# A change to a kernel

A Trainium2 kernel in Tile. Each change is traced through the code before it is run; then its result is given, and at the end why.

## The inputs

From the reference program:

~~~python
D_MODEL = 2048
BATCH = 1
SEQ = 512
DEPTH = 1
D_MIX = D_MODEL
GLA_WIDTH = D_MIX // 2
MLSTM_WIDTH = D_MIX - GLA_WIDTH
GLA_HEADS = 4
MLSTM_HEADS = 4
GLA_DV = GLA_WIDTH // GLA_HEADS
GLA_DK = GLA_DV // 2
MLSTM_DV = MLSTM_WIDTH // MLSTM_HEADS
MLSTM_DQK = MLSTM_DV // 2
GLA_QK = GLA_HEADS * GLA_DK
MLSTM_QK = MLSTM_HEADS * MLSTM_DQK
GLA_LOWRANK = 16
GLA_TAU = 16.0
CONV_WIDTH = 4
CHUNK = 64
D_FF = 4 * D_MODEL
ALPHA = (2.0 * DEPTH) ** 0.25
BETA = (8.0 * DEPTH) ** -0.25
LN_EPS = 1e-5
N_MOD = 6
SPLITS = (GLA_QK, GLA_QK, GLA_WIDTH, GLA_WIDTH, GLA_LOWRANK,
          MLSTM_QK, MLSTM_QK, MLSTM_WIDTH, MLSTM_WIDTH, MLSTM_HEADS, MLSTM_HEADS)
D_IN = sum(SPLITS)
kernel_name = "hybrid_gla_mlstm_deepnorm_adaln"
_first_inputs = setup_inputs
_narrow_inputs = setup_inputs
~~~

The reference program's inputs, by name, type and shape:

~~~text
x: float32 [1, 512, 2048]
c: float32 [1, 2048]
w_ada: float32 [1, 2048, 12288]
b_ada: float32 [1, 12288]
w_in: float32 [1, 2048, 6168]
gla_w_alpha_up: float32 [1, 16, 512]
gla_b_alpha: float32 [1, 512]
gla_norm_g: float32 [1, 1024]
mlstm_conv_w: float32 [1, 4, 1024]
mlstm_conv_b: float32 [1, 1024]
mlstm_b_i: float32 [1, 4]
mlstm_b_f: float32 [1, 4]
mlstm_norm_g: float32 [1, 1024]
w_out: float32 [1, 2048, 2048]
ln1_g: float32 [1, 2048]
ln1_b: float32 [1, 2048]
w_ff1: float32 [1, 2048, 8192]
w_ff2: float32 [1, 8192, 2048]
ln2_g: float32 [1, 2048]
ln2_b: float32 [1, 2048]
~~~

## The kernel

This version passes the check below. Parts that the changes do not touch are left out, as marked.

~~~python
import numpy as np
from contextlib import ExitStack
import concourse.bass as bass
import concourse.tile as tile
from concourse import mybir
from concourse.masks import make_identity
from concourse._compat import with_exitstack
F32 = mybir.dt.float32
F32R = mybir.dt.float32r
I32 = mybir.dt.int32
AF = mybir.ActivationFunctionType
ALU = mybir.AluOpType
PSUM = bass.MemoryType.PSUM
P = 128
S = 512
NT = S // P
D = 2048
KT = D // P
DFF = 4 * D
NH = 4
DV = 256
CB = 512
# ... lines 23 to 46 left out
def trunk_layer_kernel(
    ctx: ExitStack, tc: tile.TileContext,
    x, c, w_ada, b_ada, w_in, w_alpha, b_alpha, gla_g, conv_w, conv_b,
    b_i, b_f, ml_g, w_out, ln1_g, ln1_b, w_ff1, w_ff2, ln2_g, ln2_b, out,
):
    nc = tc.nc
    V, A, T, G = nc.vector, nc.scalar, nc.tensor, nc.gpsimd
    const = ctx.enter_context(tc.tile_pool(name="const", bufs=1))
    uy = ctx.enter_context(tc.tile_pool(name="uy", bufs=KT))
    strm = ctx.enter_context(tc.tile_pool(name="strm", bufs=3))
# ... lines 57 to 60 left out
    def mm_bank(name, shape=(P, CB)):
        turns["mm"].append(turns["mm"].pop(0))
        kind = turns["mm"][-1]
        return psum.tile(list(shape), F32, tag=kind, bufs=6 if kind == "mm" else 2, name=name)
# ... lines 65 to 69 left out
    G.memset(ones, 1.0)
    neghalf = const.tile([P, 16], F32, name="neghalf")
    G.memset(neghalf, -0.5)
# ... lines 73 to 78 left out
    def load_cols(name, parts):
        n = sum(r for _, r in parts)
        rt = side.tile([n, P], F32, tag="rawb", bufs=RING, name=name + "_r")
        at = 0
        for ap, r in parts:
            nc.sync.dma_start(rt[at:at + r, :], ap)
            at += r
# ... lines 86 to 97 left out
    def split(hi, lo, src, eng=None):
        A.copy(hi, src)
        (eng or V).tensor_tensor(lo, src, hi, ALU.subtract)
    def raw_unit(src, r0, c0, n, name, nt=2):
        raw = strm.tile([P, 2, CB], F32, tag="raw", bufs=3, name=name)
        nc.sync.dma_start(raw[:, :nt, :n],
                          src[r0:r0 + nt * P, c0:c0 + n].rearrange("(t p) c -> p t c", p=P))
        return raw
    def w_unit(src, r0, c0, n, name, eng=None, nt=2):
        raw = raw_unit(src, r0, c0, n, name + "r", nt)
        hi = strm.tile([P, 2, CB], F32R, tag="hi", name=name + "h")
        lo = strm.tile([P, 2, CB], F32R, tag="lo", name=name + "l")
        A.copy(hi[:, :nt, :n], raw[:, :nt, :n])
        pend.append(lambda: (eng or V).tensor_tensor(lo[:, :nt, :n], raw[:, :nt, :n],
                                                     hi[:, :nt, :n], ALU.subtract))
        if eng:
            settle()
        return hi, lo
    pend = []
    def settle():
        while pend:
            pend.pop(0)()
    def ring_b(name):
        return side.tile([P, DH], F32, tag="rawb", bufs=RING, name=name)
    def ada_load(v, k, h):
        raw, r0 = ring_b(f"wr{v}_{k}_{h}"), (v * KT + k) * P
        nc.sync.dma_start(raw, w_ada[r0:r0 + P, h * DH:(h + 1) * DH])
        return raw
    def ada_sum(raw, v, k, h):
        V.scalar_tensor_tensor(raw, raw, 1.0, csb[:, h * DH:(h + 1) * DH], ALU.mult, ALU.mult,
                               accum_out=msum[:, h, v * KT + k:v * KT + k + 1])
    def mod_cols(vs, k0, n):
        m, h0, h1, c_ = (t.rearrange("p (v k) -> p v k", k=KT)[:, vs, k0:k0 + n]
                         for t in (mod, msum[:, 0], msum[:, 1], cA))
        V.tensor_tensor(m, h0, h1, ALU.add)
# ... lines 133 to 135 left out
    def to_row(v, name):
# ... lines 137 to 139 left out
        A.copy(r, tp[:KT, :P])
# ... lines 141 to 144 left out
    def background():
# ... lines 146 to 148 left out
        for i, (v, k, h) in enumerate(todo):
            ada_sum(raws.pop(0), v, k, h)
            if i + RING - 1 < len(todo):
                raws.append(ada_load(*todo[i + RING - 1]))
            if (k, h) == (KT - 1, 1):
                mod_cols(slice(v, v + 1), 0, KT)
                if v in (G1, G2):
                    later.append((i + 2, lambda v=v: rowd.update({v: to_row(v, f"row{v}")})))
                if v == SH2:
                    flags.add("mods")
            while later and later[0][0] <= i:
                later.pop(0)[1]()
            yield
        while later:
            later.pop(0)[1]()
# ... lines 164 to 166 left out
    def uy_tiles(k, name):
        h = uy.tile([P, S], F32R, tag="h", name=f"{name}h{k}")
        l = uy.tile([P, S], F32R, tag="l", name=f"{name}l{k}")
# ... lines 170 to 183 left out
    def issue():
        if seq:
            ready.append(seq.pop(0)())
    def take():
        settle()
        issue()
        return ready.pop(0)
    def plan(src, c0, name, k0=0):
        for kp in range(k0 // 2, KT // 2):
            seq.append(lambda kp=kp: w_unit(src, kp * 2 * P, c0, CB, f"{name}w{kp}"))
    streams, credit, waits, flags = {}, {}, [], set()
    def advance(share):
# ... lines 196 to 199 left out
        for name, (gen, rate) in list(streams.items()):
# ... lines 201 to 208 left out
    def finish(name):
        for _ in streams.pop(name)[0]:
            pass
    jobs0 = []
    def job_stream():
        while True:
            if jobs0:
                jobs0.pop(0)()
            yield
    def flush_jobs():
        while jobs0:
            jobs0.pop(0)()
    def group(mm, name, act, step=None, js=range(4), k0=0):
        banks = {j: mm_bank(f"{name}b{j}") for j in js}
        for kp in range(k0 // 2, KT // 2):
            hi, lo = take()
            for j in js:
                for t in range(2):
                    mm(banks[j], hi, lo, t, j, 2 * kp + t, act, KT - 1, first=k0)
# ... lines 228 to 232 left out
    mix = tc.alloc_tile_pool(name="mix", bufs=1)
    def tt2k(name, shape=(P, S)):
        return mix.tile(list(shape), F32, tag="t", bufs=TB, name=name)
    def evac_qk(bank, name, scale=None, pad=0):
        o = mix.tile([P, 516], F32, tag="qk", bufs=8, name=name)
        if pad:
            G.memset(o[:, 0:pad], 0.0)
        if scale is None:
            A.copy(o[:, pad:pad + S], bank)
        else:
            A.activation(o[:, pad:pad + S], bank, AF.Copy, scale=scale)
        return o
    def v_tiles(name):
        vt = [mix.tile([P, NH, 258], F32, tag="v", bufs=NT, name=f"{name}{t}") for t in range(NT)]
        for t in vt:
            G.memset(t[:, :, 256:258], 1.0)
# ... lines 249 to 266 left out
        A.activation(uf, tp, AF.Identity, bias=modc(SH1, k), scale=modc(SC1, k))
        u_hi[k], u_lo[k] = uy_tiles(k, "u")
        split(u_hi[k], u_lo[k], uf)
    def ada_start(k0, nk):
        xb = y[1 + len(xbn) % 3].rearrange("p (t c) -> p t c", c=CB)
        nc.sync.dma_start(xb[:, :, :nk * P], xr[:, :, k0 * P:(k0 + nk) * P])
        xbn.append(k0)
        xbs.update((k0 + i, (xb, i)) for i in range(nk))
# ... lines 275 to 277 left out
        for i, u in enumerate(todo):
            ada_sum(raws.pop(0), *u)
            if i + RING - 1 < len(todo):
                raws.append(ada_load(*todo[i + RING - 1]))
            yield
        mod_cols(slice(SH1, SC1 + 1), k0, nk)
    wg = mix.tile([P, S], F32, tag="row", bufs=3, name="wg")
# ... lines 285 to 291 left out
    def split_gates():
        for i, w in enumerate(gate_w):
# ... lines 294 to 313 left out
    G.memset(maskbig, 0.0)
    G.affine_select(out=maskbig, in_=maskbig, pattern=[[1, P]], compare_op=ALU.is_ge,
# ... lines 316 to 318 left out
    G.affine_select(out=keepf, in_=ones, pattern=[[1, P]], compare_op=ALU.is_ge,
                    fill=0.0, base=0, channel_multiplier=-1)
    G.tensor_copy(keep, keepf)
    for i in range(2):
        sTb.append(const.tile([P, P], F32, name=f"sT{i}"))
        G.memset(sTb[i], 0.0)
    def partial(j):
        return y[j][:, CB:2 * CB]
    def front():
        for j in range(1, NT):
            A.copy(partial(j), y[0][:, (1, 0, 2, 3)[j] * CB:][:, :CB])
# ... lines 330 to 333 left out
    def y_room(i):
        return y[i // 2][:, 1024 + i % 2 * S:1024 + (i % 2 + 1) * S]
    def logs():
        gsum = mix.tile([P, S], F32, tag="row", bufs=3, name="gall")
        A.copy(gsum[:48], gbank[:48])
        glow = y_room(7)[:24]
        nc.sync.dma_start(glow, gsum[24:48])
        wal = ring_b("wal")[:16, :S]
        nc.sync.dma_start(wal, w_alpha)
        zg, zw = (mix.tile([80, S], F32R, tag="row", bufs=3, name=n) for n in ("zg", "zw"))
        G.memset(zg.bitcast(F32), 0.0)
        G.memset(zw.bitcast(F32), 0.0)
        for r in (0, 32):
            A.copy(zw[r:r + 16], wal)
        V.tensor_tensor(zw[64:80], wal, zw[0:16], ALU.subtract)
# ... lines 349 to 351 left out
        mi, mf = (tt2k(n, (NH, S)) for n in ("mi", "mf"))
        nc.sync.dma_start(mi, gsum[16:20])
        nc.sync.dma_start(mf, gsum[20:24])
        for r in (0, 64):
            A.copy(zg[r:r + 16], gsum[:16])
        V.tensor_tensor(zg[32:48], gsum[:16], zg[0:16], ALU.subtract)
# ... lines 358 to 370 left out
        pairs = list(zip(zs, es)) + [(mf, em)]
        for _, e in pairs:
            A.activation(e, e, AF.Exp, scale=-1.0)
        yield
        for _, e in pairs:
# ... lines 376 to 378 left out
        for z, e in pairs:
            V.scalar_tensor_tensor(z if z is mf else e, z, 0.0, e, ALU.min, ALU.subtract)
        cc.update(es=es, mi=mi, mf=mf)
        yield
    def ml_gates():
        mi, lf, gc = cc["mi"], cc["mf"], tt2k("gc", (NH, S))
# ... lines 385 to 387 left out
        V.tensor_tensor(mi, mi, gc, ALU.subtract)
        yield
        mrow, wrow = (tt2k(n, (NH, S)) for n in ("mrow", "wrow"))
# ... lines 391 to 404 left out
        A.activation(gc, gc, AF.Exp, scale=-1.0)
        yield
        tps = []
        for src, nm in ((mi, "a"), (gc, "e")):
            tps.append(aux_bank("tp" + nm))
            for n in range(NT):
                T.transpose(tps[-1][:, n * NH:(n + 1) * NH], src[:, n * P:n * P + P],
# ... lines 412 to 414 left out
        both = [mix.tile([36, S], F32R, tag="row", bufs=3, name=n) for n in ("mhl", "whl")]
        for o, r in zip(both, (mrow, wrow)):
            G.memset(o.bitcast(F32), 0.0)
            A.copy(o[0:NH], r)
        yield
        for o, r in zip(both, (mrow, wrow)):
            V.tensor_tensor(o[32:36], r, o[0:NH], ALU.subtract)
        self_ = tt2k("self", (36, S)).rearrange("p (h c) -> p h c", h=NH)
        G.memset(self_, 0.0)
        for r in (0, 32):
            for h in range(NH):
                G.affine_select(out=self_[r:r + NH, h, :], in_=ones[r:r + NH], pattern=[[0, P]],
                                compare_op=ALU.is_equal, fill=0.0, base=-h, channel_multiplier=1)
        sel = mix.tile([36, NH, P], F32R, tag="row", bufs=3, name="sel")
        A.copy(sel, self_)
        mrow, wrow = both
        mlg.update(mrow=mrow, wrow=wrow, sel=sel)
        yield
    def gla_prep(h, ops):
        e = cc["es"][h]
        q, k = gq[h][:, :S], gk[h][:, :S]
# ... lines 436 to 448 left out
        A.activation(k2, c64, AF.Exp, scale=-1.0 / TAU)
# ... lines 450 to 452 left out
        A.activation(q1, c64, AF.Exp, scale=1.0 / TAU)
# ... lines 454 to 462 left out
        A.activation(q4, c128, AF.Exp, scale=1.0 / TAU)
        A.copy(dec, q4[:, P - 1::P])
# ... lines 465 to 469 left out
    def gla_loop(h, q1, k2, k3, q4, k5, dec):
        st = mix.tile([P, 258], F32, tag="st", bufs=2, name=f"gS{h}")
        for n in range(NT):
# ... lines 473 to 484 left out
            if n < NT - 1:
                kn = mix.tile([P, P], F32, tag="kn", bufs=2, name=f"gkn{h}_{n}")
                A.copy(kn, kp[:, :P])
# ... lines 488 to 497 left out
            A.copy(yo, ob[:, :DV])
# ... lines 499 to 506 left out
        G.tensor_tensor(grs[:, h], gss[:, h], neghalf[:, :NT], ALU.pow)
    def gla():
# ... lines 509 to 511 left out
        for h in range(NH):
            flags.add(f"prep{h}")
            other = gla_prep(h + 1, ops[h + 1]) if h + 1 < NH else ml_gates()
            for n, _ in enumerate(gla_loop(h, *ops[h])):
# ... lines 516 to 523 left out
    blocks = [(sum(KBLOCKS[:i]), nk) for i, nk in enumerate(KBLOCKS)]
    def groups(i):
        return 5 if i < XBLOCKS else 4
    units = [(i, g, k) for i, (k0, nk) in enumerate(blocks) for g in range(groups(i))
             for k in range(k0, k0 + nk, 2)]
    def start_unit(n):
        if n >= len(units):
            issue()
        else:
            i, g, k = units[n]
            ready.append(w_unit(w_in, k * P, (GQ, GK, GV, GV + CB, MQ)[g], CB, f"sw{g}_{k}",
                                G, min(2, sum(blocks[i]) - k)))
    def start_evac(i, g, j, bank):
        if g < 2:
            if i == 0:
                gqk[g].append(evac_qk(bank, f"gqk{g}{j}"))
                return
            o, src = gqk[g][j][:, :S], bank
        elif g < 4:
            o, src = gv[j][:, 2 * (g - 2):2 * (g - 1), 0:DV], heads(bank)
        else:
            o, src = y[0][:, (1, 0, 2, 3)[j] * CB:][:, :CB], bank
        if i == 0:
            (V.tensor_copy if g == 3 else A.copy)(o, src)
        else:
            V.tensor_tensor(o, o, src, ALU.add)
# ... lines 550 to 553 left out
    for _ in gen:
# ... lines 555 to 557 left out
    for k, tp in enumerate(tps):
        u_tile(k, tp)
    for n, (i, g, k) in enumerate(units):
# ... lines 561 to 579 left out
        for _ in range(share):
# ... lines 581 to 590 left out
        hi, lo = ready.pop(0)
        for j in range(4):
            for t in range(min(2, k0 + nk - k)):
                (mm_N if g in (2, 3) else mm_T)(banks[j], hi, lo, t, j, k + t, act_u, k0 + nk - 1,
                                          first=k0)
            if nxt is None and n < len(units) - 1:
# ... lines 597 to 608 left out
    def conv(i):
        def taps(o, j, out):
            V.scalar_tensor_tensor(out, mqk[i][:, j:j + S], cvw_c[:, j * 8 + i:j * 8 + i + 1], o,
                                   ALU.mult, ALU.add)
        def first():
            o.append(tt2k(f"cv{i}"))
            V.tensor_scalar(o[0], mqk[i][:, 0:S], cvw_c[:, i:i + 1], cvb_c[:, i:i + 1],
                            ALU.mult, ALU.add)
            taps(o[0], 1, o[0])
        def second():
            taps(o[0], 2, o[0])
            taps(o[0], 3, mqk[i][:, 0:S])
# ... lines 621 to 634 left out
    for g in range(2):
# ... lines 636 to 640 left out
        for h in range(NH):
            waits.append((f"prep{h}", lambda i=g * NH + h, bank=banks[h]: qk_evac(i, bank)))
        rate("jobs", R_CONV)
    mv = []
    for g in range(2):
# ... lines 646 to 650 left out
        for tt in range(NT):
            A.copy(mv[tt][:, 2 * g:2 * g + 2, 0:DV], heads(banks[tt]))
    def mlstm_head(h):
# ... lines 654 to 660 left out
        A.copy(mbc, mb)
        q, k = mqk[h], mqk[NH + h][:, :S]
        wl = mix.tile([P, NT], F32, tag="wl", bufs=2, name=f"wl{h}")
        V.tensor_copy(wl, wb[:, P - 1::P])
        qw = tt2k(f"qw{h}")
        V.scalar_tensor_tensor(qw, q[:, :S], QSCALE, wb, ALU.mult, ALU.mult)
        yield
        wk = mix.tile([P, NT], F32, tag="wk", bufs=2, name=f"wk{h}")
        V.tensor_tensor(wk, acol[:, :, h], mbc[:, P - 1::P], ALU.subtract)
        A.activation(wk, wk, AF.Exp)
        wt = mbc
        for n in range(NT):
            sl = slice(n * P, n * P + P)
            V.scalar_tensor_tensor(wt[:, sl], mbc[:, sl], acol[:, n, h:h + 1], maskbig,
                                   ALU.subtract, ALU.max)
        yield
        A.activation(wt, wt, AF.Exp, scale=-1.0)
# ... lines 678 to 680 left out
        for n in range(NT):
# ... lines 682 to 711 left out
            elif n < NT - 1:
                V.scalar_tensor_tensor(st[:, :DV + 1], st[:, :DV + 1], wl[:, n:n + 1],
# ... lines 714 to 719 left out
        hr = mix.tile([P, NT], F32, tag="hr", bufs=2, name=f"hr{h}")
        V.tensor_scalar(hr, hmv[:, :, 1], EPS, None, ALU.add)
        G.tensor_tensor(hr, hr, neghalf[:, :NT], ALU.pow)
        yield
        for n in range(NT):
            yo = y[n][:, 1024 + h * DV:1024 + (h + 1) * DV]
            V.tensor_scalar(yo, yo, hmv[:, n, 0:1], hr[:, n:n + 1], ALU.subtract, ALU.mult)
# ... lines 727 to 743 left out
    def yT(k):
# ... lines 745 to 749 left out
        A.activation(y_hi[k], tp, AF.Copy, scale=gcol)
        V.scalar_tensor_tensor(y_lo[k], tp, gcol, y_hi[k], ALU.mult, ALU.subtract)
# ... lines 752 to 755 left out
    for i in range(2 * NH):
        A.activation(mqk[i][:, 0:S], mqk[i][:, 0:S], AF.Silu)
# ... lines 758 to 783 left out
    ff = tc.alloc_tile_pool(name="ff2", bufs=1)
    def layer_stats(st, name):
# ... lines 786 to 789 left out
        G.tensor_tensor(rs, rs, neghalf[:, :1], ALU.pow)
# ... lines 791 to 797 left out
    def blk(b):
        return slice(b * CB, (b + 1) * CB)
    def cols(ap):
        return ap.rearrange("p (b c) -> p b c", c=CB)
    def out_proj(b, tts):
        banks = group(mm_N, f"wo{b}_{tts[0]}", (y_hi, y_lo), js=tts)
        tmps = []
        for tt in tts:
            tmps.append(ff.tile([P, CB], F32, tag="tmp", bufs=4, name=f"ot{b}_{tt}"))
# ... lines 807 to 810 left out
        for tt, tmp in zip(tts, tmps):
            jobs0.append(lambda a=(tmp, z[:, b, tt], st[:, tt, b, :]): rest(*a))
    def z_load(b):
        nc.sync.dma_start(z[:, b], x[:, blk(b)].rearrange("(t p) c -> p t c", p=P))
    HB = 256
# ... lines 816 to 819 left out
    xd = hdram.tile([S, D], F32, name="xd")
    def norm1(half):
        tts = (2 * half, 2 * half + 1)
        while jobs0:
            jobs0.pop(0)()
# ... lines 825 to 827 left out
        for b in range(NCB):
            for t, (mu, rs) in zip(tts, stats):
                V.tensor_scalar(z[:, b, t], z[:, b, t], mu, rs, ALU.subtract, ALU.mult)
# ... lines 831 to 835 left out
        for k in range(KT + 3):
            if k < KT:
                tps[k] = aux_bank(f"zT{half}_{k}")
                for i, t in enumerate(tts):
                    T.transpose(tps[k][:, i * P:(i + 1) * P],
                                z[:, k // 4, t, k % 4 * P:(k % 4 + 1) * P], ident)
            if 0 <= k - 1 < KT:
                ufs[k - 1] = u2(half, k - 1, tps.pop(k - 1))
            if 0 <= k - 2 < KT:
                ua[half, k - 2] = u2_tile(half, k - 2)
                A.copy(ua[half, k - 2][:, 0], ufs[k - 2])
            if 0 <= k - 3 < KT:
                q = ua[half, k - 3]
                V.tensor_tensor(q[:, 1], ufs.pop(k - 3), q[:, 0], ALU.subtract)
# ... lines 850 to 853 left out
    def u2(half, k, tp):
# ... lines 855 to 869 left out
    for nb, n in ((0, 2), (1, 1)):
        for h in range(n):
            plan(w_ff1, nb * CB, f"f1_{nb}_{h}")
# ... lines 873 to 876 left out
    for b in range(NCB - 1):
        out_proj(b, list(range(NT)))
# ... lines 879 to 892 left out
    hd = [hdram.tile([CB, S], F32, name=f"hd{n}") for n in range(DFF // CB)]
    def uft(name):
        return pa21.tile([P, HB], F32, tag="uf", bufs=4, name=name)
    def store_h(nb, j, h):
        nc.sync.dma_start(hd[nb][j * P:(j + 2) * P, :].rearrange("(j p) t -> p j t", p=P),
                            h.rearrange("p (j t) -> p j t", j=2))
    def f1_units(halves, banks, first=None, ahead=None):
        for kp in range(KP):
            hi, lo = take()
# ... lines 902 to 908 left out
            for j in range(4):
                sl = slice(j * P, (j + 1) * P)
                for t in range(2):
                    for h in halves:
                        o = banks[j][:, h * HB:(h + 1) * HB]
                        q = ua[h, 2 * kp + t]
                        start = kp == 0 and t == 0 and h == halves[0]
                        last = kp == KP - 1 and t == 1 and h == halves[-1]
                        T.matmul(o, lhsT=hi[:, t, sl], rhs=q[:, 0], start=start, stop=False)
                        T.matmul(o, lhsT=hi[:, t, sl], rhs=q[:, 1], start=False, stop=False)
                        T.matmul(o, lhsT=lo[:, t, sl], rhs=q[:, 0], start=False, stop=last)
# ... lines 920 to 925 left out
    def scratch(what, at, n):
        turn[what] = (turn.get(what, -1) + 1) % n
        return zs_[at + turn[what]]
    def f1_relu(banks, later=None):
        hs = [scratch("h", 0, 4) for _ in range(2)]
        def on_v():
            for j in (1, 3):
                V.tensor_scalar(hs[j // 2][:, S:], banks[j], 0.0, None, ALU.max)
        for j in (0, 2):
            A.activation(hs[j // 2][:, :S], banks[j], AF.Relu)
        if later is None:
            on_v()
        else:
            later.append(on_v)
        return hs
    def f1_square(nb, hs):
        for i, h in enumerate(hs):
            A.activation(h, h, AF.Square)
            store_h(nb, 2 * i, h)
    def ln_rows(g_ap, b_ap, b, name, tag="raw"):
        if tag:
            gb = strm.tile([P, 2, CB], F32, tag=tag, bufs=3, name=name)
        else:
            gb = ff3.tile([P, 2, CB], F32, tag="b1", bufs=6, name=name)
        for i, ap in enumerate((g_ap, b_ap)):
            nc.sync.dma_start(gb[:, i, :], ap[0:1, blk(b)].broadcast_to([P, CB]))
# ... lines 952 to 954 left out
    def sums_add(i):
        r = scratch("sr", 4, 2).rearrange("p (j t) -> p j t", j=4)
        a11, a12, a21, a22 = (r[:, j] for j in range(4))
        for j, q in enumerate((ua[0, 2 * i], ua[0, 2 * i + 1], ua[1, 2 * i], ua[1, 2 * i + 1])):
            V.tensor_tensor(r[:, j], q[:, 0], q[:, 1], ALU.add)
        V.tensor_tensor(a22, a21, a22, ALU.subtract)
        V.tensor_tensor(a21, a21, a11, ALU.subtract)
        V.tensor_tensor(a11, a22, a11, ALU.subtract)
# ... lines 963 to 968 left out
        sumq.append(((s1, a22), (s3, a21), (s2, a11), (s4, a12)))
    def sums_hi():
        for q, a in sumq[0]:
            A.copy(q[:, 0], a)
    def sums_lo():
        if sumq:
            for q, a in sumq.pop(0):
                V.tensor_tensor(q[:, 1], a, q[:, 0], ALU.subtract)
# ... lines 977 to 981 left out
    def w_combos(raw, name, f_slot):
        b12, b11, b22, b21 = (raw[:, j * HB:(j + 1) * HB] for j in range(4))
        f = f_slot(name + "f")
        n1, t3, t2, t4 = (f[:, j * HB:(j + 1) * HB] for j in range(4))
        V.tensor_tensor(halves(f[:, :S]), halves(raw[:, HB:3 * HB]),
                        b12.unsqueeze(1).to_broadcast([P, 2, HB]), ALU.add)
        V.tensor_tensor(t2, b22, n1, ALU.add)
        V.tensor_tensor(t4, b21, t2, ALU.add)
        return f
    def halves(t):
        return t.rearrange("p (e t) -> p e t", e=2)
    def w_b(name):
        return (f1p.tile([P, 3 * HB], F32R, tag=g, bufs=3, name=name + g) for g in ("bh", "bl"))
    def w_t(name):
        return (flat(strm.tile([P, 2, CB], F32R, tag=g, name=name + g)) for g in ("hi", "lo"))
    def w_ops(bh, bl, th, tl):
        def op(h, l, j):
            return h[:, j * HB:(j + 1) * HB], l[:, j * HB:(j + 1) * HB]
        return {1: op(bh, bl, 0), 3: op(bh, bl, 1), 2: op(bh, bl, 2),
                5: op(th, tl, 0), 7: op(th, tl, 1), 6: op(th, tl, 2), 4: op(th, tl, 3)}
    def w_operands(src, r0, c0, name, between, f_slot):
        raw = flat(raw_unit(src, r0, c0, CB, name))
        bh, bl = w_b(name)
        th, tl = w_t(name)
        A.copy(bh, raw[:, HB:])
        f = w_combos(raw, name, f_slot)
        if between:
            between.pop(0)()
        A.copy(th, f)
        if between:
            between.pop(0)()
        V.tensor_tensor(bl, raw[:, HB:], bh, ALU.subtract)
        V.tensor_tensor(tl, f, th, ALU.subtract)
        return w_ops(bh, bl, th, tl)
    first = []
    def first_unit():
        raw = flat(raw_unit(w_ff1, 0, 2 * CB, CB, "f1_2_0"))
        th, tl = w_t("f1_2_0")
        f = w_combos(raw, "f1_2_0", f1_slot)
        split(th, tl, f)
        first.extend((raw, th, tl))
    def first_rest():
        raw, th, tl = first
        bh, bl = w_b("f1_2_0")
        split(bh, bl, raw[:, HB:])
        return w_ops(bh, bl, th, tl)
    banks = [mm_bank(f"f1b{j}") for j in range(4)]
    stream("norm", norm1(1), R_NORM[1])
    f1_units((0,), banks)
    finish("norm")
    f1_units((1,), banks, EARLY_SUMS - KP)
    f1_square(0, f1_relu(banks))
    banks = [mm_bank(f"f1c{j}") for j in range(4)]
    f1_units((0, 1), banks, EARLY_SUMS, first_unit)
    sums_lo()
    pa21.release()
    f1p = tc.alloc_tile_pool(name="f1p", bufs=1, side="right")
    ORDER = (1, 2, 3, 7, 5, 6, 4)
    PASS = (1, 2, 5, 7, 3, 6, 4)
    ENTER = (2, 1) * 4
    CP = 6
    begin = [sum(ENTER[:g]) for g in range(len(ENTER) + 1)]
    NF = begin[-1]
    group_of = [list(range(begin[g], begin[g + 1])) for g in range(len(ENTER))]
    runs = [[f for g in (r - 1, r) if 0 <= g < len(ENTER) for f in group_of[g]]
            for r in range(len(ENTER) + 1)]
    units = [("S", r, k, i) for r, fs in enumerate(runs) for k in range(7) for i in range(len(fs))]
    NU = len(units)
    for b in range(NCB):
        units += [("C", b, i, 0) for i in range(CP)]
    def at_pass(r, k):
        return units.index(("S", r, k, 0))
    jobs = {}
    def at(n, fn):
        jobs.setdefault(n, []).append(fn)
    def slot(g, name):
        if g in ("h", "l"):
            return uy.tile([P, S], F32R, tag=g, name=name)
        return ff3.tile([P, S], F32R, tag="s", bufs=16, name=name)
    lows = []
    def low_parts():
        while lows:
            lows.pop(0)()
    HOME = {"a": (0, "h"), "b": (3, "l"), "c": (3, "s")}
    fours, left = {}, {}
    def kind_of(f):
        g = [f in fs for fs in group_of].index(True)
        return "c" if g % 2 else "ab"[f - begin[g]]
    def fetch_four(f):
        raw = z[:, HOME[kind_of(f)][0]]
# ... lines 1072 to 1091 stand in the diff
            return strm.tile([P, 2, CB], F32, tag="raw", bufs=3, name=name)
        return ff3.tile([P, 2, CB], F32, tag=f"b{(r + j + 1) % 2}", bufs=6, name=name)
    def quarter_load(r, e, i, j):
        f, c0 = runs[r][e], (r + 1) % 2 * 2 * CB + (j - 1) * CB
        t = quarter_tile(r, i, j, f"w{r}_{f}_{i}{j}")
# ... lines 1097 to 1121 stand in the diff
        h, l = (slot(g, f"{name}{e}") for e, g in enumerate(tags))
# ... lines 1123 to 1130 stand in the diff
    def c_pair(i):
        hops[i] = h_operands(4 * NF + 2 * i, "hhll")
    def c_load(c):
        if c < NCB * CP:
            b, i = divmod(c, CP)
            craws[c] = raw_unit(w_ff2, (4 * NF + 2 * i) * P, b * CB, CB, f"f2_{b}_{i}")
    def w_plain(c):
# ... lines 1138 to 1144 stand in the diff
        if n < NU:
# ... lines 1146 to 1156 stand in the diff
            for k, w in enumerate(WHEN[kind_of(f)]):
                r, k_ = g - 1 + w // 7, w % 7
                if g == 0:
                    if k < (3 if kind_of(f) == "a" else 5):
                        continue
                    r, k_ = 0, k > 4
                todo.setdefault((r, k_), []).append(lambda f=f, k=k: left_operand(f, k))
# ... lines 1164 to 1173 stand in the diff
    R7, R8 = at_pass(len(runs) - 2, 0), at_pass(len(runs) - 1, 0)
# ... lines 1175 to 1182 stand in the diff
        if nb < DFF // CB:
            ahead.append(w_operands(w_ff1, i * 2 * P, nb * CB, f"f1_{nb}_{i}", waiting, f1_slot))
        else:
            prepare2(n - DFF // CB * KP)
    def beside_last(i):
        a, b = group_of[0]
        if i == 2:
            fetch_four(a)
# ... lines 1191 to 1202 stand in the diff
    ahead.append(first_rest())
    rest.pop()()
    prepare(2 * KP + 1)
    f1_square(1, hs)
    turns["mm"] = ["aux"] * 2 + ["mm"] * 6
    for nb in range(2, DFF // CB):
        pb = {m: mm_bank(f"fp{nb}_{m}", (P, 2, HB)) for m in ORDER}
        for i in range(KP):
            if (nb, i) == (DFF // CB - 1, 1):
                f1_places[:] = "f1b", 4, 2
            prepare(nb * KP + i + LOOK)
            ops = ahead.pop(0)
            for m in ORDER if (nb, i) != (2, 0) else ORDER[3:] + ORDER[:3]:
                (wh, wl), q = ops[m], us[i][m]
                for j in range(2):
                    o, sl = pb[m][:, j], slice(j * P, (j + 1) * P)
                    T.matmul(o, lhsT=wh[:, sl], rhs=q[:, 0], start=i == 0 and j == 0, stop=False)
                    T.matmul(o, lhsT=wh[:, sl], rhs=q[:, 1], start=False, stop=False)
                    T.matmul(o, lhsT=wl[:, sl], rhs=q[:, 0], start=False,
                             stop=i == KP - 1 and j == 1)
            if nb == DFF // CB - 1:
                beside_last(i)
        g1, g2 = (scratch("h", 0, 4) for _ in range(2))
        h1, h2 = (g.rearrange("p (j t) -> p j t", j=2) for g in (g1, g2))
        pu = scratch("pu", 4, 1).rearrange("p (e j t) -> p e j t", e=2, j=2)
# ... lines 1228 to 1238 stand in the diff
            ff3 = ctx.enter_context(tc.tile_pool(name="ff3", bufs=1))
            for i, j in ((2, 1), (1, 2), (2, 2)):
# ... lines 1241 to 1246 stand in the diff
        def relu(gs=(g2, g1)):
            for g in gs:
                A.activation(g, g, AF.Relu)
        def square(nb=nb, gs=(g2, g1)):
            for g, j in zip(gs, (0, 2)):
                A.activation(g, g, AF.Square)
                store_h(nb, j, g)
        waiting += [relu, square]
    def last_load(b, x2, t):
        if t % 2 == 0:
            x2.append(ff3.tile([P, 2, CB], F32, tag="b1", bufs=6, name=f"x2_{b}_{t}"))
        nc.sync.dma_start(x2[t // 2][:, t % 2], xd[t * P:(t + 1) * P, blk(b)])
    act, w2 = ([], []), {}
    def tail_h(i):
        for h, l in h_operands(tail + 2 * i, "ssss"):
            act[0].append(h)
            act[1].append(l)
    def tail_w(b, i):
        raw = raw_unit(w_ff2, (tail + 2 * i) * P, b * CB, CB, f"wl{b}_{i}")
        for t in range(2):
            V.tensor_tensor(raw[:, t, :], raw[:, t, :], g2b[b], ALU.mult)
        for t in range(2):
            w2[b, 2 * i + t] = h_split(raw[:, t, :], "hl", f"wl{b}_{i}_{t}_")
    def last_x2(x2, gb, t):
        x = x2[t // 2][:, t % 2]
        V.tensor_tensor(x, x, gb[:, 0, :], ALU.mult)
        V.tensor_tensor(x, x, gb[:, 1, :], ALU.add)
    def last_z(b, x2, t):
        zs = z[:, b, t]
        V.tensor_tensor(zs, zs, g2b[b], ALU.mult)
        V.scalar_tensor_tensor(zs, x2[t // 2][:, t % 2], ALPHA, zs, ALU.mult, ALU.add)
    def seven(pb, ops, f, m, first, last):
        (wh, wl), (qh, ql) = ops, left[f, m]
        for e in range(2):
            for j in range(2):
                sl = slice(e * HB + j * P, e * HB + (j + 1) * P)
                T.matmul(pb[j], lhsT=qh[:, sl], rhs=wh[:, e], start=first and e == 0, stop=False)
                T.matmul(pb[j], lhsT=qh[:, sl], rhs=wl[:, e], start=False, stop=False)
                T.matmul(pb[j], lhsT=ql[:, sl], rhs=wh[:, e], start=False, stop=last and e == 1)
    def plain(pb, ops, hq, first, last):
        hi, lo = ops
        for tt in range(NT):
            sl = slice(tt * P, (tt + 1) * P)
            for t in range(2):
                uh, ul = hq[t]
                T.matmul(pb[tt], lhsT=uh[:, sl], rhs=hi[:, t], start=first and t == 0, stop=False)
                T.matmul(pb[tt], lhsT=uh[:, sl], rhs=lo[:, t], start=False, stop=False)
                T.matmul(pb[tt], lhsT=ul[:, sl], rhs=hi[:, t], start=False, stop=last and t == 1)
    sums = [hdram.tile([P, 7 * 2 * CB], F32, name=f"sums{h}") for h in range(2)]
    begun, stages = set(), [4, 5, 2, 3]
    def evac(pb, r, k):
        if r == len(runs) - 1:
            stages[:] = [p if p > 3 else p + 4 for p in stages]
        stages.append(stages.pop(0))
        st_ = zs_[stages[-1]]
        for j in range(2):
            A.copy(st_[:, j * CB:(j + 1) * CB], pb[j])
        h = (r + 1) % 2
        o = sums[h][:, k * 2 * CB:(k + 1) * 2 * CB]
        if (h, k) in begun:
            G.dma_start(o, st_, accum_op=ALU.add)
        else:
            nc.sync.dma_start(o, st_)
        begun.add((h, k))
    def sums_load(h, j, q, k):
# ... lines 1312 to 1318 stand in the diff
        V.tensor_tensor(c11, p[1], p[2], ALU.add)
        V.tensor_tensor(p[6], p[1], p[6], ALU.add)
        yield
        V.tensor_tensor(p[7], p[6], p[7], ALU.subtract)
        V.tensor_tensor(p[6], p[6], p[5], ALU.subtract)
        V.tensor_tensor(c22, p[5], p[7], ALU.subtract)
        yield
# ... lines 1326 to 1332 stand in the diff
            at(NU + n0 + i, lambda a=(h, j, q, k): sums_load(*a))
        for i in range(3):
            at(NU + n1 + i, lambda steps=steps: next(steps))
    g2b = []
    for n, (kind, b, i, e) in enumerate(units):
        first = i == 0
        if kind == "S":
            first, last = e == 0, e == len(runs[b]) - 1
            if first:
                pb = [mm_bank(f"gp{n}_{t}") for t in range(2)]
        else:
            first, last = i == 0, i == CP - 1
        if first and kind == "C":
            pb = [mm_bank(f"gp{n}_{t}") for t in range(NT)]
            if b == 0:
                for i_ in range(NCB):
                    g2b.append(slot("s", f"g2b{i_}").bitcast(F32))
                    nc.sync.dma_start(g2b[i_], rowd[G2][0:1, blk(i_)].broadcast_to([P, CB]))
            x2, gb = [], []
            at(n, lambda b=b, gb=gb: gb.append(ln_rows(ln1_g, ln1_b, b, f"ln1r{b}", None)))
            for t in range(NT):
                at(n + 1 + t, lambda b=b, x2=x2, t=t: last_load(b, x2, t))
# ... lines 1355 to 1360 stand in the diff
                    at(n + 1 + 2 * i_, lambda i=i_: tail_w(0, i))
            if b == 3:
                for i_ in range(2, 7):
# ... lines 1364 to 1371 stand in the diff
            seven(pb, ahead.pop(0), runs[b][e], PASS[i], first, last)
            if last:
                evac(pb, b, i)
            continue
        plain(pb, ahead.pop(0), hops[i], first, last)
        if last:
            for tt in range(NT):
                V.tensor_tensor(z[:, b, tt], z[:, b, tt], pb[tt], ALU.add)
            for t in range(NT):
                at(n + 1 + t, lambda b=b, x2=x2, t=t: last_z(b, x2, t))
    tail_w(3, 1)
    for n in sorted(jobs):
        for fn in jobs.pop(n):
            fn()
    tot = zp.tile([P, NT, NCB], F32, name="tot")
    sqs = zp.tile([P, NT, NCB], F32, name="sqs")
    gbs = [ln_rows(ln2_g, ln2_b, b, f"ln2r{b}", "hi" if b < 2 else "lo") for b in range(NCB)]
    mus, rss, nms = [], [], []
    def column(tag, t):
        return zp.tile([P, 1], F32, tag=tag, bufs=4, name=f"l2{tag}{t}")
    def last_sum(t, b):
        bank, sl = mm_bank(f"fl{t}_{b}"), slice(t * P, (t + 1) * P)
        for k in range(4):
            wh, wl_ = w2[b, k]
            hh, hl = act[0][k][:, sl], act[1][k][:, sl]
            T.matmul(bank, lhsT=hh, rhs=wh, start=k == 0, stop=False)
            T.matmul(bank, lhsT=hh, rhs=wl_, start=False, stop=False)
            T.matmul(bank, lhsT=hl, rhs=wh, start=False, stop=k == 3)
        zs = z[:, b, t]
        if t < NT - 1:
            V.scalar_tensor_tensor(zs, bank, 1.0, zs, ALU.mult, ALU.add,
                                   accum_out=tot[:, t, b:b + 1])
        else:
            V.tensor_tensor(zs, zs, bank, ALU.add)
            V.bn_stats(st[:, t, b, :], zs)
    def last_mean(t):
        mu, nmu = column("lmu", t), column("lnmu", t)
        V.tensor_reduce(mu, tot[:, t], mybir.AxisListType.X, ALU.add)
        V.tensor_scalar(nmu, mu, -1.0 / D, None, ALU.mult)
        V.tensor_scalar(mu, mu, 1.0 / D, None, ALU.mult)
        for b in range(NCB):
            if b % 2 == 0:
                sq = ff3.tile([P, 2, CB], F32, tag="b1", bufs=6, name=f"sq{t}_{b}")
            A.activation(sq[:, b % 2], z[:, b, t], AF.Square, bias=nmu, accum_out=sqs[:, t, b:b + 1])
        mus.append(mu)
    def last_scale(t):
        if t < NT - 1:
            rs = column("lrs", t)
            V.tensor_reduce(rs, sqs[:, t], mybir.AxisListType.X, ALU.add)
            V.tensor_scalar(rs, rs, 1.0 / D, EPS, ALU.mult, ALU.add)
            G.tensor_tensor(rs, rs, neghalf[:, :1], ALU.pow)
        else:
            mu, rs = layer_stats(st[:, t], f"l2_{t}")
            mus.append(mu)
        rss.append(rs)
    def last_norm(t, bs):
        if t == len(nms):
            nms.append(column("lnm", t))
            V.tensor_scalar(nms[t], mus[t], rss[t], -1.0, ALU.mult, ALU.mult)
            for b in ON_A[t]:
                A.activation(z[:, b, t], z[:, b, t], AF.Identity, bias=nms[t], scale=rss[t])
        for b in bs:
            zs, g, a = z[:, b, t], gbs[b][:, 0, :], gbs[b][:, 1, :]
            if b not in ON_A[t]:
                V.scalar_tensor_tensor(zs, zs, mus[t], g, ALU.subtract, ALU.mult)
                V.scalar_tensor_tensor(zs, zs, rss[t], a, ALU.mult, ALU.add)
            else:
                V.tensor_tensor(zs, zs, g, ALU.mult)
                (V if (t, b) in ON_V else G).tensor_tensor(zs, zs, a, ALU.add)
            nc.sync.dma_start(out[t * P:(t + 1) * P, blk(b)], zs)
    for t in range(NT):
        for b in range(NCB):
            last_sum(t, b)
            if t < NT - 1 and b == NCB - 1:
                last_mean(t)
            step = b + (t == NT - 1)
            if t and step == 1:
                last_scale(t - 1)
            if t and step in (2, 3):
                last_norm(t - 1, (0, 1) if step == 2 else (2, 3))
# ... lines 1452 to 1454 left out
_INS = ["x", "c", "w_ada", "b_ada", "w_in", "gla_w_alpha_up", "gla_b_alpha", "gla_norm_g",
        "mlstm_conv_w", "mlstm_conv_b", "mlstm_b_i", "mlstm_b_f", "mlstm_norm_g", "w_out",
        "ln1_g", "ln1_b", "w_ff1", "w_ff2", "ln2_g", "ln2_b"]
_DROP = ("x", "w_ada", "w_in", "gla_w_alpha_up", "mlstm_conv_w", "w_out", "w_ff1", "w_ff2")
def kernel(**inputs):
# ... lines 1460 to 1464 left out
    for name in _INS:
# ... lines 1466 to 1472 left out
        args.append(nc.dram_tensor(f"in_{name}_dram", a.shape, mybir.dt.from_np(a.dtype),
                                   kind="ExternalInput").ap())
    args.append(nc.dram_tensor("out_0_dram", (S, D), F32, kind="ExternalOutput").ap())
# ... lines 1476 to 1478 left out
    return r.results[0]["out_0_dram"].reshape(1, S, D)
~~~

## The check

Each version is built for the chip and then run in the instruction-level simulator with its race detector on. The run must end, and the outputs must be finite and agree with the reference within bounds. A version can fail by a data race, a semaphore race, a deadlock, NaN or inf, wrong values, a read of memory that it has not written, or a refusal by the build. The simulator fills memory that was never written with NaN and refuses most reads of bytes that still belong to an earlier tile. Tile gives a tile its slot at its first write; tiles of one tag take their slots in the order in which the code first writes them, while other ready work may be reordered; a deadlock over slots is found when the kernel is built.

## Change 1, to the kernel above

~~~diff
--- before.py
+++ after.py
@@ -1072,20 +1072,29 @@
         nc.sync.dma_start(raw, hd[f].rearrange("(t p) c -> p t c", p=P))
         v = raw.rearrange("p (e t) (o c) -> p e t o c", t=2, o=2)
         fours[f] = {(1 + o, 1 + t): v[:, :, t, o] for t in range(2) for o in range(2)}
+    stage = {"high": [], "low": []}
     def left_operand(f, k):
         q, m = fours[f], PASS[k]
-        low_parts()
+        src = q[{1: (1, 1), 2: (1, 2), 5: (2, 1), 7: (1, 1), 3: (1, 2), 6: (1, 1), 4: (2, 2)}[m]]
+        def high():
+            h, l = (slot(HOME[kind_of(f)][1], f"a{f}_{m}{e}") for e in "hl")
+            A.copy(halves(h), src)
+            left[f, m] = h, l
+            stage["low"].append(lambda: V.tensor_tensor(halves(l), src, halves(h), ALU.subtract))
+        if m not in (5, 3):
+            return high()
         if m == 5:
             V.tensor_tensor(q[1, 1], q[2, 1], q[1, 1], ALU.subtract)
             V.tensor_tensor(q[2, 1], q[2, 1], q[2, 2], ALU.subtract)
-        if m == 3:
+        else:
             V.tensor_tensor(q[1, 1], q[1, 1], q[2, 2], ALU.subtract)
             V.tensor_tensor(q[1, 2], q[1, 2], q[1, 1], ALU.add)
-        src = q[{1: (1, 1), 2: (1, 2), 5: (2, 1), 7: (1, 1), 3: (1, 2), 6: (1, 1), 4: (2, 2)}[m]]
-        h, l = (slot(HOME[kind_of(f)][1], f"a{f}_{m}{e}") for e in "hl")
-        A.copy(halves(h), src)
-        lows.append(lambda: V.tensor_tensor(halves(l), src, halves(h), ALU.subtract))
-        left[f, m] = h, l
+        stage["high"].append(high)
+    def left_step(*new):
+        lo, hi = stage["low"], stage["high"]
+        stage.update(low=[], high=[])
+        for fn in lo + hi + list(new):
+            fn()
     quarters = {}
     def quarter_tile(r, i, j, name):
         if r == 0 and (i, j) == (1, 1):
@@ -1097,25 +1106,32 @@
         src = w_ff2[4 * f * P:4 * (f + 1) * P, c0:c0 + CB]
         nc.sync.dma_start(t, src.rearrange("(e t p) c -> p e t c", t=2, p=P)[:, :, i - 1])
         quarters[r, e, i, j] = t
+    SUM = {5: ((1, 1), (1, 2)), 7: ((1, 2), (2, 2)), 6: ((1, 1), (2, 2)), 4: ((1, 1), (2, 1))}
+    def right_sum(r, k, e):
+        if PASS[k] in SUM:
+            o, x = (quarters[r, e, *q] for q in SUM[PASS[k]])
+            V.tensor_tensor(o, x, o, ALU.add)
     def right_operand(r, k, e):
         m = PASS[k]
-        q = {(i, j): quarters[r, e, i, j] for i in (1, 2) for j in (1, 2)
-             if (r, e, i, j) in quarters}
-        if len(runs[r]) == 1:
-            low_parts()
-        for m_, o, x in ((5, (1, 1), (1, 2)), (7, (1, 2), (2, 2)), (6, (1, 1), (2, 2)),
-                         (4, (1, 1), (2, 1))):
-            if m == m_:
-                V.tensor_tensor(q[o], q[x], q[o], ALU.add)
-        src = q[{1: (1, 1), 2: (2, 1), 5: (1, 1), 7: (1, 2), 3: (2, 2), 6: (1, 1), 4: (1, 1)}[m]]
+        src = quarters[r, e, *{1: (1, 1), 2: (2, 1), 5: (1, 1), 7: (1, 2), 3: (2, 2), 6: (1, 1),
+                               4: (1, 1)}[m]]
         h, l = (strm.tile([P, 2, CB], F32R, tag=g, name=f"w{r}_{e}_{m}{g}") for g in ("hi", "lo"))
         A.copy(h, src)
         low_parts()
         lows.append(lambda: V.tensor_tensor(l, src, h, ALU.subtract))
         ahead.append((h, l))
+    sums_at = {}
+    for n, (_, r, k, e) in enumerate(units[:NU]):
+        sums_at.setdefault(max(0, n - min(4, len(runs[r]) + 1)), []).append((r, k, e))
+    def right_sums(n):
+        for u in sums_at.pop(n, ()):
+            right_sum(*u)
     hraws, craws, hops = {}, {}, {}
-    def h_fetch(ft):
-        hraws[ft] = strm.tile([P, 2, S], F32, tag="raw", bufs=3, name=f"hr{ft}")
+    def h_fetch(ft, pool=None):
+        if pool:
+            hraws[ft] = pool.tile([P, 2, S], F32, tag="b1", bufs=6, name=f"hr{ft}")
+        else:
+            hraws[ft] = strm.tile([P, 2, S], F32, tag="raw", bufs=3, name=f"hr{ft}")
         r0 = ft % 4 * P
         nc.sync.dma_start(hraws[ft], hd[ft // 4][r0:r0 + 2 * P, :].rearrange("(t p) c -> p t c", p=P))
     def h_split(src, tags, name):
@@ -1123,8 +1139,6 @@
         split(h, l, src)
         return h, l
     def h_operands(ft, tags):
-        if ft not in hraws:
-            h_fetch(ft)
         raw = hraws.pop(ft)
         a2 = h_split(raw[:, 1], tags[:2], f"ha{ft}")
         return h_split(raw[:, 0], tags[2:], f"hb{ft}"), a2
@@ -1138,7 +1152,7 @@
         hi, lo = (strm.tile([P, 2, CB], F32R, tag=g, name=f"f2_{c}{g}") for g in ("hi", "lo"))
         low_parts()
         split(hi, lo, craws.pop(c))
-        c_load(c + 2)
+        c_load(c + 3)
         ahead.append((hi, lo))
     tail = 4 * NF + 2 * CP
     def prepare2(n):
@@ -1146,11 +1160,7 @@
             right_operand(*units[n][1:])
         elif n < len(units):
             w_plain(n - NU)
-    WHEN = {"a": (1, 1, 4, 4, 7, 8, 8), "b": (4, 4, 7, 7, 8, 8, 8), "c": (4, 4, 4, 7, 7, 8, 8)}
-    def spread(r, k, fns):
-        fs = len(runs[r])
-        for i, fn in enumerate(fns):
-            at(at_pass(r, k) + i * fs // len(fns), fn)
+    WHEN = {"a": (1, 1, 4, 4, 7, 8, 8), "b": (4, 4, 7, 7, 8, 8, 8), "c": (4, 4, 4, 7, 8, 8, 8)}
     todo = {}
     for g, fs in enumerate(group_of):
         for f in fs:
@@ -1164,10 +1174,13 @@
             if g:
                 at(at_pass(g - 2 if kind_of(f) == "a" else g - 1,
                            3 if kind_of(f) == "a" else 2), lambda f=f: fetch_four(f))
+    lefts = {}
     for (r, k), fns in todo.items():
-        spread(r, k, fns)
+        fs = len(runs[r])
+        for i, fn in enumerate(fns):
+            lefts.setdefault(at_pass(r, k) + i * fs // len(fns), []).append(fn)
     for r, fs in enumerate(runs):
-        lead = (8, 5, 1, -2) if len(fs) > 1 else (8, 5, 3, 2)
+        lead = (8, 5, 3, 1) if len(fs) > 1 else (8, 5, 3, 2)
         for (i, j), d in zip(((1, 1), (2, 1), (1, 2), (2, 2)), lead):
             for e in range(len(fs) if r else 0):
                 at(at_pass(r, 0) - d + e, lambda a=(r, e, i, j): quarter_load(*a))
@@ -1175,8 +1188,8 @@
     for i, (n0, n) in enumerate(((0, 4), (1, 5), (7, 12), (8, 13), (9, 14), (15, 20))):
         at(R7 + n0, lambda i=i: h_fetch(4 * NF + 2 * i))
         at(R7 + n, lambda i=i: c_pair(i))
-    for c in range(2):
-        at(R8 + 1 + 2 * c, lambda c=c: c_load(c))
+    for c in range(3):
+        at(R8 + c, lambda c=c: c_load(c))
     ahead, waiting = [], []
     def prepare(n):
         nb, i = divmod(n, KP)
@@ -1191,12 +1204,12 @@
             fetch_four(b)
         if i in (5, 6):
             quarter_load(0, i - 5, 1, 1)
-        for f, ks in ((a, {4: 0, 5: 1, 7: 2}), (b, {4: 0, 5: 1, 6: 2, 7: 3})):
-            if i in ks:
-                left_operand(f, ks[i])
+        new = {4: ((a, 0), (b, 0)), 5: ((a, 1), (b, 1)), 6: ((b, 2),), 7: ((a, 2), (b, 3))}
+        if i in new:
+            left_step(*(lambda u=u: left_operand(*u) for u in new[i]))
         if i == KP - 1:
-            left_operand(b, 4)
             low_parts()
+            left_step(lambda: left_operand(b, 4))
     LOOK = 2
     rest = []
     hs = f1_relu(banks, rest)
@@ -1228,11 +1241,6 @@
         p1, u2 = pu[:, 0], pu[:, 1]
         lo_, hi_ = slice(0, HB), slice(HB, S)
         A.copy(p1, pb[1])
-        A.copy(h2[:, :, lo_], pb[3])
-        V.tensor_tensor(h1[:, :, lo_], p1, pb[2], ALU.add)
-        V.tensor_tensor(u2, p1, pb[6], ALU.add)
-        V.tensor_tensor(p1, u2, pb[7], ALU.subtract)
-        V.tensor_tensor(u2, u2, pb[5], ALU.subtract)
         if nb == DFF // CB - 1:
             ob.release()
             f1p.release()
@@ -1241,6 +1249,15 @@
                 for e in range(len(runs[0])):
                     quarter_load(0, e, i, j)
             prepare2(LOOK)
+        A.copy(h2[:, :, lo_], pb[3])
+        V.tensor_tensor(h1[:, :, lo_], p1, pb[2], ALU.add)
+        if nb == DFF // CB - 1:
+            low_parts()
+        V.tensor_tensor(u2, p1, pb[6], ALU.add)
+        V.tensor_tensor(p1, u2, pb[7], ALU.subtract)
+        V.tensor_tensor(u2, u2, pb[5], ALU.subtract)
+        if nb == DFF // CB - 1:
+            right_sums(0)
         V.tensor_tensor(h2[:, :, hi_], pb[5], p1, ALU.subtract)
         V.tensor_tensor(h2[:, :, lo_], h2[:, :, lo_], u2, ALU.subtract)
         V.tensor_tensor(h1[:, :, hi_], p1, pb[4], ALU.add)
@@ -1312,7 +1329,7 @@
         t = ff3.tile([P, 2, CB], F32, tag="b0", bufs=6, name=f"q{h}_{j}_{k}")
         n = min(2, 7 - k)
         src = sums[h].rearrange("p (k j c) -> p k j c", k=7, j=2)
-        nc.sync.dma_start(t[:, :n], src[:, k:k + n, j])
+        G.dma_start(t[:, :n], src[:, k:k + n, j])
         q.update((PASS[k + i], t[:, i]) for i in range(n))
     def z_sums(h, j, p):
         c11, c12, c21, c22 = (z[:, 2 * h + b, 2 * i + j] for i in range(2) for b in range(2))
@@ -1326,7 +1343,7 @@
         V.tensor_tensor(c12, p[3], p[6], ALU.subtract)
         V.tensor_tensor(c21, p[7], p[4], ALU.add)
         yield
-    for h, j, n0, n1 in ((0, 0, -4, 0), (0, 1, 0, 3), (1, 0, 5, 7), (1, 1, 10, 12)):
+    for h, j, n0, n1 in ((0, 0, -2, 1), (0, 1, 0, 3), (1, 0, 5, 7), (1, 1, 10, 12)):
         q = {}
         steps = z_sums(h, j, q)
         for i, k in enumerate((0, 4, 2, 6)):
@@ -1355,6 +1372,7 @@
                 at(n + 2 + t, lambda x2=x2, gb=gb, t=t: last_x2(x2, gb[0], t))
             if b == 0:
                 for i_ in range(2):
+                    at(n + 1 + i_, lambda i=i_: h_fetch(tail + 2 * i, ff3))
                     at(n + 3 + 2 * i_, lambda i=i_: tail_h(i))
             if b == 2:
                 for i_ in range(2):
@@ -1364,8 +1382,10 @@
                     at(n - 1 + min(i_, 5), lambda i=i_: tail_w(i // 2, i % 2))
         if n:
             prepare2(n + LOOK)
-        if n in (2, 4):
+            right_sums(n)
+        if n in (1, 2):
             waiting.pop(0)()
+        left_step(*lefts.pop(n, ()))
         for fn in jobs.pop(n, ()):
             fn()
         if kind == "S":
~~~

### Trace

1. The hunks, in order.
- `left_operand`: the high half (A copy) and low half (V subtract) go through `stage`, advanced by `left_step`; for m = 5 and 3 the high half is itself one step late. Tags h, l, s; z[:,0], z[:,3].
- `right_operand`: its four in-place sums move to `right_sum`, keyed in `sums_at`; the `low_parts()` for one-member runs is removed.
- `h_fetch` gains a `pool` (tag b1); `h_operands` no longer fetches; `c_load(c + 3)`, three first loads (tag raw, 3 slots).
- `WHEN["c"]`, the `lefts` table, quarter leads (8, 5, 3, 1).
- `beside_last` order; the pool change moves up in the last f1 block; `right_sums(0)`.
- `sums_load` issues on G; its first start moves from -4 to -2.
- Main loop: `right_sums(n)` after `prepare2(n + LOOK)`, `waiting` pops at 1 and 2, `left_step` before the jobs.

2. Left halves: can a deferred low read a source that a later m has rewritten? `left_step` runs `lo + hi + list(new)`, so last step's lows precede new rewrites.
- Run 0, `(0, 0)`: a3 at n=0, a4 at n=1. The m=7 low runs at n=1 before m=3 rewrites q[1,1].
- `(0, 4)` for c: offsets 0,0,1. c0 and c1 at n=8, c2 at n=9; c0's low is first at n=9.
- `(1, 1)`: c4 and c5 share n=17. c5 only reads q[1,1], after c4's rewrite, as m=6 expects.
- `(2, 0)`: a4, b2, b3 one apart; b3's low runs before b4.
- `beside_last` i=7: the second `left_step` runs b3's low before b4 rewrites q[1,1].
No pair in one step has a reader of a block followed by a rewriter of it.

3. Is z[:,3] refilled under a pending left? b and c share it. b5 and b6 run at n=3, their lows at n=4 in `left_step`, and the fetch of c is a job of n=4, issued after. At run 2, b6 is at n=40, its low at n=41, the c fetch a job of 41. At run 1, c6 is at 18, its low at 19, the b fetch at 20. The order `left_step` then `jobs` closes it.

4. Slots of h, l, s: 14 tiles per f of 16. Next a0 comes at n=18, when m=1 was last read at n=14; a1 at n=19, after n=17 read m=2. Enough slots have earlier readers.

5. Quarter tiles, 6 slots each of b0 and b1. Run 2 starts at 35: (1,1) loads at 27+e into b0, where run 1's (1,2) has its last low at 22+e. (2,2) loads at 34+e into b1, where run 1's (1,1) has its last low at 31+e. Each slot's readers come earlier in the code.

6. b0 at the sums: loads at NU-2, NU-1, NU, NU+1 for (0,0), steps at NU+1 to NU+3. The fourth load (k=6) is registered before step 0 at NU+1. The seventh tile, at NU+2, takes the slot of p[1], p[2], whose last reader was step 0. Run 8's (1,1) has its low at NU-2. Loads on G follow the accumulating writes of h=0, last from run 7, through Tile's dependency; the Trainium skill's DMA page requires a completion wait there, and Tile emits it.

7. b1 for the tail: `h_fetch` at NU+1 and NU+2, one `gb`, two `x2`: 5 of 6. They are read at NU+3 and NU+5. ft=60 and 62 give rows 0 and 256 of hd[15], stored at n=2.

8. raw with three loads ahead: `tail_w` in block 2 may meet three live raws. Is that a deadlock? The slot is freed by the next `w_plain`, whose split uses strm hi/lo, while `tail_w` splits into uy tags. That split does not depend on `tail_w`, and ready work may be reordered, so the cycle does not form.

9. `waiting` at n=1 and 2: relu, then square, on two of zs_[0..3]. The first evac uses zs_[4] at n=1, and zs_[2] only on the third. Tile orders the reuse of these regions.

10. Right sums: must each sum land after the earlier low of its block and before its own copy? Unit u's copy is issued at iteration u-2 by `prepare2(n + LOOK)`, its low at u-1. The sum is issued at u - min(4, len+1), after that iteration's `prepare2`.
- len 3: sum at u-4; the previous operand of the same e, at u-3, has its low at u-4 inside `prepare2`, just ahead. Copy at u-2. Correct.
- len 2: sum at u-3, previous low at u-3 ahead of it, copy at u-2. Correct.
- len 1: sum at u-2, copy at u-2. The text is `prepare2(n + LOOK)` then `right_sums(n)`, so the copy comes first.

11. Does a run of length 1 exist? `ENTER = (2, 1) * 4` gives groups 2,1,2,1,...; `runs[8]` holds only group 7, length 1. Its units are R8..R8+6, and passes k = 2, 3, 5, 6 (m = 5, 7, 6, 4) have sums. For m=5, u=R8+2: at iteration R8, `A.copy(h, src)` reads (1,1) unsummed, then `right_sum` adds (1,2) to it. Tile keeps this write after the read.

12. Is the operand then wholly wrong? The low is queued and runs at iteration R8+1 as `l = src - h`, with src now summed. So h is the old block, rounded, and l is new minus h: their sum is nearly the right block, but l is as large as a weight rather than a rounding remainder.
- `seven` forms qh*wh + qh*wl + ql*wh and drops ql*wl. That drop is harmless only for a small wl; here it loses about ql times a full-size weight. l is also itself stored as F32R.
- m=4: at its iteration `right_operand` copies (1,1), `low_parts` then finishes m=6, then the sum adds (2,1). m=6 stays right in sum, and m=4 has the same defect. The removed `low_parts()` for length 1 is what formerly let the sum stand between.

13. Extent: four of seven products of run 8, on the output half h=1, one 512-row block of 8192. The result is finite and no race arises. The Trainium skill does not say how many bits F32R keeps, and the bounds are not printed; the three-product split through the kernel suggests bounds that a single F32R product would miss.

14. Forecast: slots, z reuse and DRAM order close. The one fault found is certain on every schedule: run 8's high halves are taken before their sums, so four products lose the correction term. Its size against the bounds is uncertain, so wrong values are the likelier outcome, with a pass possible if the bounds are loose.

Verdict before the run: it gives wrong values (chance of passing: 39 in 100).

### Result

The version deadlocked.

~~~text
DeadlockException: Deadlock detected!
Tile wl0_0_18662 (needed by I-18663, InstDMACopy from kernel.py::103) is waiting for a slot of tag 'raw' of pool 'strm' (bufs=3); all of that tag's slots are held by f2_2_4_18570, f2_2_5_18612, f2_3_0_18651.
Tile x2_3_2_18988 (needed by I-18989, InstDMACopy from kernel.py::1275) is waiting for a slot of tag 'b1' of pool 'ff3' (bufs=6); all of that tag's slots are held by ln1r2_18620, ln1r3_18864, x2_1_2_18505, x2_2_0_18660, x2_2_2_18745, x2_3_0_18897.
If the tiles on a line above must be live at the same time, raise bufs= for their tag or give some of them another tag.
  line 1496, in kernel: with tile.TileContext(nc) as tc:
~~~

## Trying a fix

On the first line, `wl0_0` of `tail_w(0, 0)` wants a `raw` slot at NU+13. `w_plain(15)` has just issued `c_load(c + 3)`, so `f2_2_4`, `f2_2_5` and `f2_3_0` hold all three. The first is freed by `w_plain(16)` at NU+14, after the tail's V and A work in the code. The second line shows that later V work stood still: `x2_1_2` waits for `last_z` of NU+14 and NU+15. Loading two ahead left one slot. The wait recurs at NU+15, so `wl0_0` and `wl0_1` need other room; b0 has at least two free slots there and keeps three loads ahead. From `wl1_0` on, raw has room. Separately, steps 10 to 12 hold: sums of one-member runs should precede their copies, after the pending low, so that the low half stays a rounding remainder.

~~~diff
--- before.py
+++ after.py
@@ -99,6 +99,9 @@
         A.copy(hi, src)
         (eng or V).tensor_tensor(lo, src, hi, ALU.subtract)
-    def raw_unit(src, r0, c0, n, name, nt=2):
-        raw = strm.tile([P, 2, CB], F32, tag="raw", bufs=3, name=name)
+    def raw_unit(src, r0, c0, n, name, nt=2, pool=None):
+        if pool:
+            raw = pool.tile([P, 2, CB], F32, tag="b0", bufs=6, name=name)
+        else:
+            raw = strm.tile([P, 2, CB], F32, tag="raw", bufs=3, name=name)
         nc.sync.dma_start(raw[:, :nt, :n],
                           src[r0:r0 + nt * P, c0:c0 + n].rearrange("(t p) c -> p t c", p=P))
@@ -1114,4 +1117,7 @@
     def right_operand(r, k, e):
         m = PASS[k]
+        if len(runs[r]) == 1:
+            low_parts()
+            right_sum(r, k, e)
         src = quarters[r, e, *{1: (1, 1), 2: (2, 1), 5: (1, 1), 7: (1, 2), 3: (2, 2), 6: (1, 1),
                                4: (1, 1)}[m]]
@@ -1123,5 +1129,6 @@
     sums_at = {}
     for n, (_, r, k, e) in enumerate(units[:NU]):
-        sums_at.setdefault(max(0, n - min(4, len(runs[r]) + 1)), []).append((r, k, e))
+        if len(runs[r]) > 1:
+            sums_at.setdefault(max(0, n - min(4, len(runs[r]) + 1)), []).append((r, k, e))
     def right_sums(n):
         for u in sums_at.pop(n, ()):
@@ -1280,5 +1287,5 @@
             act[1].append(l)
     def tail_w(b, i):
-        raw = raw_unit(w_ff2, (tail + 2 * i) * P, b * CB, CB, f"wl{b}_{i}")
+        raw = raw_unit(w_ff2, (tail + 2 * i) * P, b * CB, CB, f"wl{b}_{i}", 2, None if b else ff3)
         for t in range(2):
             V.tensor_tensor(raw[:, t, :], raw[:, t, :], g2b[b], ALU.mult)
~~~

At NU+13 b0 holds at most the four tiles of the last `sums_load` group, so `wl0_0` is at most the fifth of six; by NU+15 that group is finished. At NU+19 raw holds only two plain loads, leaving room for `wl1_0`. No tag gains bytes. Run 8 again gets pending low, sum, copy, each sum once. The remaining risk is a fault among the deferred left halves or the earlier sum loads, which the deadlock hid. Chance of passing: 80 in 100.

The patched version passed the check.

The run confirms that `wl0_0` and `wl0_1` in `b0` cure the deadlock with three plain loads still ahead. That the bounds require the `right_operand` hunk is not shown. It restores the old order for one-member runs; change 1 had put those sums in the iteration of their own copies, so no early sum is given up there. That later V work stood still is inferred from the held tiles. The patched version was not run on a chip.

## Why change 1 failed

A slot is held until the tile's last reader, so a tag's live tiles are counted at the newcomer's first write; `bufs=3` is in the code, and the holding is in the message. The reader that frees the oldest load ends in a V subtract, and the tail's V multiply stands before it: likely V's order closes the cycle. Before the change, `c_load(c + 2)` kept one slot free at that point.

On a chip. The build stops while the instructions are being ordered, so no program exists and nothing reaches a chip.

The trace in hindsight. Step 8 went wrong. It found the three live raws and asked about the deadlock, then closed it: "That split does not depend on `tail_w`, and ready work may be reordered, so the cycle does not form." It checked tile dependencies and the `hi`/`lo` tags, but not what the engines share: `tail_w`'s multiply and the subtract of `w_plain(16)` are both on V. A permission to reorder was taken to cover V, whose order `tc.manual_schedule` fixes here. Step 14's "slots, z reuse and DRAM order close" repeats the error for slots.

Steps 10 to 12 read the code rightly: in run 8 the high half is copied before its sum. High plus low still adds up but for the F32R rounding of a larger low half, and the dropped `ql*wl` grows. Whether that leaves the bounds, as steps 13 and 14 thought likely, these two runs do not show: the build stopped before any value was computed, and the patched version had the order mended.

Step 7 counted `b1` for block 0 only; the message's `b1` line lies in later blocks.

To carry over. When a prefetch is deepened on a tag shared with another loader, count the live tiles at that loader's first request, and check whether the instruction that frees the oldest one stands behind the loader or one of its consumers on any engine whose order is fixed, as by `tc.manual_schedule`.
